# A change to a kernel

A Trainium2 kernel in raw Bass. Each change is traced through the code before it is run; then its result is given, and at the end why.

## The inputs

From the reference program:

~~~python
D_MODEL = 2048
BATCH = 1
SEQ = 256
DEPTH = 2
F32 = jnp.float32
ALPHA = (2.0 * DEPTH) ** 0.25
BETA = (8.0 * DEPTH) ** -0.25
RWKV_HEAD_DIM = 64
RWKV_DIM = D_MODEL // 2
RWKV_HEADS = RWKV_DIM // RWKV_HEAD_DIM
DECAY_LORA = 96
ICL_LORA = 96
GATE_LORA = 256
W_DECAY_SCALE = 0.606531
RWKV_GN_EPS = 64e-5
RWKV_SHIFT_COLS = 3 * RWKV_DIM + DECAY_LORA + ICL_LORA + GATE_LORA
GLA_HEADS = 4
GLA_VDIM = D_MODEL // 2
GLA_KDIM = GLA_VDIM // 2
GLA_DK = GLA_KDIM // GLA_HEADS
GLA_DV = GLA_VDIM // GLA_HEADS
GLA_GATE_LORA = 16
GLA_GATE_NORMALIZER = 16.0
GLA_CHUNK = 64
AB_IN = RWKV_SHIFT_COLS + 2 * GLA_KDIM + GLA_VDIM + GLA_GATE_LORA + GLA_VDIM
AB_OUT = RWKV_DIM + GLA_VDIM
DIFF_HEAD_DIM = 64
DIFF_V_DIM = 2 * DIFF_HEAD_DIM
DIFF_HEADS = D_MODEL // DIFF_V_DIM
DIFF_Q_DIM = DIFF_HEADS * 2 * DIFF_HEAD_DIM
DIFF_VDIM_TOT = DIFF_HEADS * DIFF_V_DIM
Q_BLOCK = 128
ROPE_THETA = 10000.0
D_FF = -(-(8 * D_MODEL) // (3 * 256)) * 256
N_EVEN = (DEPTH + 1) // 2
~~~

The reference program's inputs, by name, type and shape:

~~~text
x: float32 [1, 256, 2048]
c: float32 [1, 2048]
ada_w: float32 [2, 2, 2048, 6144]
ada_b: float32 [2, 2, 6144]
ln_g: float32 [2, 2, 2048]
ln_b: float32 [2, 2, 2048]
ffn_w_in: float32 [2, 2048, 11264]
ffn_w_out: float32 [2, 5632, 2048]
ab_w_in: float32 [1, 2048, 6608]
ab_w_out: float32 [1, 2048, 2048]
rwkv_mu: float32 [1, 3520]
rwkv_w0: float32 [1, 2, 1024]
rwkv_w_up: float32 [1, 2, 96, 1024]
rwkv_a0: float32 [1, 1024]
rwkv_a_up: float32 [1, 96, 1024]
rwkv_g_up: float32 [1, 256, 1024]
rwkv_k_k: float32 [1, 1024]
rwkv_k_a: float32 [1, 1024]
rwkv_r_k: float32 [1, 16, 64]
rwkv_gn_g: float32 [1, 1024]
rwkv_gn_b: float32 [1, 1024]
gla_gate_up: float32 [1, 2, 16, 512]
gla_gate_b: float32 [1, 2, 512]
gla_norm_g: float32 [1, 256]
diff_w_in: float32 [1, 2048, 6144]
diff_w_out: float32 [1, 2048, 2048]
diff_lambda: float32 [1, 4, 64]
diff_subln_g: float32 [1, 128]
~~~

## The kernel

This version passes the check below. Parts that the changes do not touch are left out, as marked.

~~~python
from contextlib import ExitStack
import numpy as np
import concourse.bass as bass
from concourse import mybir
ALU = mybir.AluOpType
ACT = mybir.ActivationFunctionType
F32 = mybir.dt.float32
F32R = mybir.dt.float32r
AX_X = mybir.AxisListType.X
P = 128
D = 2048
SEQ = 256
NT = SEQ // P
KT = D // P
W = 512
UK = 4
# ... lines 17 to 20 left out
PAIRS = RW // P
# ... lines 22 to 27 left out
GH = 4
DK = 128
DV = 256
# ... lines 31 to 94 left out
def build_trunk(nc, x_in, c_in, ada_w, ada_b, ln_g, ln_b, ffn_w_in, ffn_w_out, ab_w_in, ab_w_out,
# ... lines 96 to 98 left out
    with ExitStack() as ctx:
        def sb(name, shape, dt=F32, stack=ctx):
            return stack.enter_context(nc.sbuf_tensor("s_" + name, shape, dt))
        def sem(name):
            return ctx.enter_context(nc.semaphore(name))
# ... lines 104 to 126 left out
        ysum = sb("ysum", [P, NT, D], stack=r1)
# ... lines 128 to 136 left out
        wh = sb("wh", [P, 2, UK, W], F32R, stack=r2)
        wl = sb("wl", [P, 2, UK, W], F32R, stack=r2)
        hth = sb("hth", [P, KT, SEQ], F32R, stack=r2)
        htl = sb("htl", [P, KT, SEQ], F32R, stack=r2)
# ... lines 141 to 187 left out
        L_kdt = sb("L_kdt", [P, 2, 2, NT, P], stack=r2)
# ... lines 189 to 193 left out
        L_x = z[:, 0, 0:GH * 2 * SEQ].rearrange("p (h d t) -> p h d t", d=2, t=SEQ)
        L_b = z[:, 1, 0:GH * 2 * SEQ].rearrange("p (h d t) -> p h d t", d=2, t=SEQ)
        L_gg = L_e3[:, 2, 0]
        L_up = z[:, 0, GH * 2 * SEQ:Z_WD].rearrange("p (d n) -> p d n", d=2)
        L_kb = z[:, 0, GH * 2 * SEQ:Z_WD].rearrange("p (b d t) -> p b d t", b=2, t=SEQ)
        L_kd = z[:, 1, GH * 2 * SEQ:Z_WD].rearrange("p (b d t) -> p b d t", b=2, t=SEQ)
        L_att = adawf[:, 0:1024].rearrange("p (b d i n) -> p b d i n", b=2, d=2, n=P)
        L_S = adawf[:, 1024:2560].rearrange("p (d c n) -> p d c n", d=2, n=DV)
        L_o = adawf[:, 2560:3584].rearrange("p (b i n) -> p b i n", b=2, n=DV)
        L_sq = adawf[:, 3584:4096].rearrange("p (i n) -> p i n", n=DV)
# ... lines 204 to 218 left out
        pa = ctx.enter_context(nc.psum_tensor("pa", [P, 2, W], F32))
        pb = ctx.enter_context(nc.psum_tensor("pb", [P, 2, W], F32))
        py = ctx.enter_context(nc.psum_tensor("py", [P, 2, W], F32))
        pt = ctx.enter_context(nc.psum_tensor("pt", [P, 2, W], F32))
        L1, L2, ROWS = py[:, 0], pt[:, 0], pa[:, 0]
# ... lines 224 to 230 stand in the diff
        ones = cst[:, C_ONES:C_ONES + P]
        heads1 = cst[:, C_HEADS:C_HEADS + P]
        pair_mask = cst[:, C_LEVEL:C_LEVEL + 2 * CH].rearrange("p (d n) -> p d n", d=2)
        level_masks = cst[:, C_LEVEL + 2 * CH:C_LEVEL + 2 * CH + 8 * HB].rearrange("p (d l n) -> p d l n", d=2, l=4)
        eye2 = cst[:, C_I2:C_I2 + CH]
        eye4 = cst[:, C_FOLD:C_FOLD + HB]
        own_block = cst[:, C_OWN:C_OWN + CH]
# ... lines 238 to 257 left out
        OUT_UNITS = ((0, 0), (0, 1), (0, 2), (1, 0), (1, 1), (1, 2), (0, 3), (1, 3),
# ... lines 259 to 271 left out
        EARLY = sorted([(ABC * s + 2 + i, s + 1, i) for s in range(3) for i in range(8)]
# ... lines 273 to 290 left out
        lo_done = sem("lo_done")
        unit_done = sem("unit_done")
# ... lines 293 to 301 left out
        pa_done = sem("pa_done")
# ... lines 303 to 311 left out
        pa_free = sem("pa_free")
# ... lines 313 to 351 left out
        tail_done = sem("tail_done")
# ... lines 353 to 360 left out
        head_done = sem("head_done")
# ... lines 362 to 368 left out
        g_exps = sem("g_exps")
        g_prod = sem("g_prod")
        g_att = sem("g_att")
        g_kdt_done = sem("g_kdt_done")
        g_kdt = sem("g_kdt")
        g_attm = sem("g_attm")
        g_kv = sem("g_kv")
        g_states = sem("g_states")
        g_o = sem("g_o")
        g_sq = sem("g_sq")
        g_var = sem("g_var")
        g_rstd = sem("g_rstd")
        g_on = sem("g_on")
        g_oT = sem("g_oT")
        split_hi = sem("split_hi")
        split_lo = sem("split_lo")
# ... lines 385 to 436 left out
        def load_unit(sp, c, s, src, width=W, first=False):
            if not first:
                sp.wait_ge(lo_done, c * 4 + s + 1)
# ... lines 440 to 463 left out
        def high(act, c, s, width=W):
            act.wait_ge(raw_in[s], c * 16 + (16 * len(JOBS) + 16))
            act.wait_ge(unit_done, c * 4 + s + 1)
            act.activation(wh[:, s % 2, :, 0:width], raw[:, s, :, 0:width], ACT.Copy).then_inc(hi_done, 1)
        def low(dve, c, s, width=W):
            dve.wait_ge(hi_done, c * 4 + s + 1)
            dve.tensor_tensor(wl[:, s % 2, :, 0:width], raw[:, s, :, 0:width],
                              wh[:, s % 2, :, 0:width].bitcast(F32), ALU.subtract).then_inc(lo_done, 1)
        def low_first(dve, c, half):
            k = slice(2 * half, 2 * half + 2)
            dve.wait_ge(hi_done, c * 4 + 1)
            dve.tensor_tensor(wl[:, 0, k], raw[:, 0, k], wh[:, 0, k].bitcast(F32),
                              ALU.subtract).then_inc(lo_done if half else lo_first, 1)
# ... lines 477 to 521 left out
        def early_cols(pe, g):
            last = max(n for n in range(len(EARLY)) if EARLY[n][1] == g)
            pe.wait_ge(ada_step, JOB_STEPS + 2 * last + 2)
# ... lines 525 to 550 left out
        def rows_copy(act, m):
            act.wait_ge(rows_done, KT * m + KT)
            act.activation(wide[:, 0:W], ROWS, ACT.Copy).then_inc(rows_copied, 1)
# ... lines 554 to 581 left out
        def fold_cols(pe, g, n, bank=None):
# ... lines 583 to 586 left out
        def fold_store(dve, g, bank=None):
# ... lines 588 to 603 left out
        def cond_store(dve, j, bank=None):
# ... lines 605 to 609 left out
        def multiply(pe, c, s, lhs, bank, width=W, start=True, stop=True, tile0=None, k0=None,
                     free=None, groups=None, first=None, mid=None):
            if first is None:
                pe.wait_ge(lo_done, c * 4 + s + 5)
            hi, lo = lhs
            for i in range(NT):
                if free is not None:
                    pe.wait_ge(free[0], free[1] * 2 + 1 + i)
                for k in range(UK):
                    if first is not None and i == 0 and k == 0:
                        pe.wait_ge(lo_first, first)
                    if first is not None and i == 0 and k == 2:
                        pe.wait_ge(lo_done, c * 4 + s + 5)
                    if groups is not None and i == 0 and k % 2 == 0:
                        pe.wait_ge(h_lo, groups + k // 2 + 1)
                    kk = (k0 if k0 is not None else UK * s) + k
                    a_hi, a_lo = hi[:, kk, i * P:(i + 1) * P], lo[:, kk, i * P:(i + 1) * P]
                    w_hi, w_lo = wh[:, s % 2, k, 0:width], wl[:, s % 2, k, 0:width]
                    o = bank[:, i, 0:width]
                    pe.matmul(o, a_hi, w_hi, start=start and k == 0, stop=False)
                    pe.matmul(o, a_hi, w_lo, start=False, stop=False)
                    mm = pe.matmul(o, a_lo, w_hi, start=False, stop=stop and k == UK - 1)
                if i == 0 and tile0 is not None:
                    mm.then_inc(tile0, 1)
                if i == 0 and mid is not None:
                    mid()
            mm.then_inc(unit_done, 1)
        def project(pe, c, n, lhs, done, free, bank, width=W, call=None, between=None, ready=None, mid=None):
            for s in range(4):
                if ready is not None:
                    pe.wait_ge(ready, 2 * s + 2)
                multiply(pe, c, s, lhs, bank, width, start=(s == 0), stop=(s == 3), tile0=done if s == 3 else None,
                         free=(free, n) if s == 0 else None, groups=None if call is None else 8 * call + 2 * s,
                         first=call if s == 0 else None, mid=None if mid is None else lambda s=s: mid(s))
                if between is not None:
                    between(s)
# ... lines 646 to 661 left out
        def turn_project(pe, call, c, n):
            turn_pe(pe, call, range(0, 3))
            project(pe, c, n, (hth, htl), pa_done, pa_free, pa, call=call,
                    mid=lambda s: turn_pe(pe, call, (range(3, 4), range(4, 6), range(6, 8), ())[s]))
        def turn_act(act, call, c, groups=range(0, 8)):
            shift = small[:, 16:32] if call else ada[:, 0, 0:16]
            for g in groups:
# ... lines 669 to 679 left out
                act.activation(hth[:, k - 1], htmp[:, g % 2, 0], ACT.Copy).then_inc(h_hi, 1)
# ... lines 681 to 698 left out
        def turn_dve(dve, call, c, part=None):
# ... lines 700 to 715 left out
            def lower(g):
                dve.wait_ge(h_hi, call * 8 + g + 1)
                dve.tensor_tensor(htl[:, 2 * g:2 * g + 2, :], htmp[:, g % 2],
                                  hth[:, 2 * g:2 * g + 2, :].bitcast(F32), ALU.subtract).then_inc(h_lo, 1)
# ... lines 720 to 747 left out
        def split_act(act, call):
            for g in range(KT // 2):
                act.activation(hth[:, 2 * g:2 * g + 2], xf[:, 2 * g:2 * g + 2], ACT.Copy).then_inc(split_hi, 1)
        def split_dve(dve, call):
            for g in range(KT // 2):
                dve.wait_ge(split_hi, call * 8 + g + 1)
                dve.tensor_tensor(htl[:, 2 * g:2 * g + 2], xf[:, 2 * g:2 * g + 2],
                                  hth[:, 2 * g:2 * g + 2].bitcast(F32), ALU.subtract).then_inc(split_lo, 1)
        def gate_pe(pe, n, g, bank, late=False):
            if g == 0 and n == 0:
                pe.wait_ge(ada_out, len(JOBS) + 5)
            elif g == 0:
                pe.wait_ge(ada_out, FIRST_JOBS + 3 * n + 1)
            if late:
                pe.wait_ge(gate_out, n * 4)
            elif n * 4 + g >= 2:
                pe.wait_ge(gate_out, n * 4 + g - 1)
            for m in range(4):
                k = 32 + 4 * g + m
                mm = pe.matmul(bank[:, m * P:(m + 1) * P], ada[:, n, k:k + 1].to_broadcast((P, P)), ident,
                               start=True, stop=True)
            mm.then_inc(gate_mm, 1)
        def gate_act(act, n, g, bank):
            act.wait_ge(gate_mm, n * 4 + g + 1)
            act.activation(gate_bc[:, g * W:(g + 1) * W], bank, ACT.Copy, bias=1.0).then_inc(gate_out, 1)
# ... lines 773 to 794 left out
        def end_last(dve, i, bank, free, scale):
            cols = slice(3 * W, 4 * W)
            dve.tensor_tensor(ysum[:, i, cols], bank, gate_bc[:, cols], ALU.mult).then_inc(free, 1)
# ... lines 798 to 815 left out
        def end_pool(pool, n, between=None):
            pool.wait_ge(ln_in, n * 32 + 32)
            quarters = [(i, slice(q * W, (q + 1) * W)) for q in range(4) for i in range(NT)]
            for m, (i, cols) in enumerate(quarters):
                if m == 0:
                    pool.wait_ge(h_lo, 8 * n + (12 if between is not None else 16))
                    pool.sem_inc(passed, 1)
                elif between is not None and m in (4, 6):
# ... lines 824 to 827 left out
            if between is not None:
# ... lines 829 to 831 left out
                between()
# ... lines 833 to 836 left out
        def out_sp(sp, c0, wv, first=0):
            for q in range(first, 4):
                for s in range(4):
                    load_unit(sp, c0 + q, s, wv[s, :, :, q * W:(q + 1) * W])
        def out_act(act, c0, n0, n, ahead=0):
            end_load(act, n)
            for q in range(4):
                for s in range(4):
# ... lines 845 to 854 stand in the diff
        def out_dve(dve, c0, n0, n, ahead=0):
            for q in range(4):
                for s in range(4):
                    if q or s >= ahead:
                        low(dve, c0 + q, s)
                    if q and s == 2:
                        if n == 0:
                            dve.wait_ge(x_in_sem, 32)
                        dve.wait_ge(pa_free, 2 + 2 * (n0 + q))
                        end_block(dve, n, q - 1)
            dve.wait_ge(pa_done, n0 + 4)
# ... lines 866 to 882 stand in the diff
            t1, t2 = A_tmp[:, 0], A_tmp[:, 1]
            def wave(at):
                return cst[:, at:at + 32 * NT].rearrange("p (i f) -> p i f", f=32).unsqueeze(2).to_broadcast((P, NT, 4, 32))
            pool.tensor_tensor(t1, x1, wave(C_SIN), ALU.mult)
# ... lines 887 to 894 left out
        def at_pair_bank(m):
            return pb[:, m % 2]
        def ffn_sp(sp, c0, layer, u0, groups):
            w_in = ffn_w_in[layer].rearrange("(s i p) (h g w) -> h g s p i w", p=P, i=UK, h=2, w=W)
            w_out = ffn_w_out[layer].rearrange("(g i p) (q w) -> g q p i w", p=P, i=UK, w=W)
            for n in range(8):
                load_unit(sp, c0 + n // 4, n % 4, w_in[n // 4, 0, n % 4])
# ... lines 902 to 905 left out
            def step(g):
                for n in range(8):
                    load_unit(sp, g * 3 + (c0 - 1) + n // 4, n % 4, w_in[n // 4, bass.ds(g, 1), n % 4])
                    if g <= 2 * groups and n:
                        part(g, n - 1)
                for q in range(4):
                    load_unit(sp, g * 3 + (c0 + 1), q, w_out[bass.ds(g - 1, 1), q])
# ... lines 913 to 918 left out
        def ffn_act(act, c0, f, n_pa, n):
            def gate_up(c, g, first=False):
# ... lines 921 to 925 left out
                act.wait_ge(pa_done, g + (n_pa - f + 1))
                act.activation(gu[:, 0], pa[:, 0], ACT.Silu).then_inc(pa_free, 1)
                high(act, c + 1, 1)
                act.wait_ge(unit_done, c * 4 + 6)
                act.activation(gu[:, 1], pa[:, 1], ACT.Silu).then_inc(pa_free, 1)
                high(act, c + 1, 2)
                high(act, c + 1, 3)
            def turned(g, to=guh):
                act.wait_ge(gu_turned, g + 1)
                act.activation(to[:, 0:2].rearrange("p k t -> p (k t)"), pt[:, 0], ACT.Copy)
                act.activation(to[:, 2:4].rearrange("p k t -> p (k t)"), pb[:, 0], ACT.Copy).then_inc(guh_ready, 1)
# ... lines 937 to 957 left out
        def ffn_dve(dve, c0, f, u0, n_end, p0):
            def product(i, c, g):
                if i == 0:
                    dve.wait_ge(pb_done, g + 1)
                    dve.wait_ge(pa_free, 2 * g + 2 * (n_of[f] - f) + 3)
                else:
                    dve.wait_ge(unit_done, c * 4 + 10)
                    dve.wait_ge(pa_free, 2 * g + 2 * (n_of[f] - f) + 4)
                dve.tensor_tensor(gu[:, i], gu[:, i], pb[:, i], ALU.mult).then_inc(pb_free, 1)
            def add(c, q, u):
                for i in range(NT):
                    if i == 0:
                        dve.wait_ge(py_done, u + 1)
                    else:
                        dve.wait_ge(unit_done, c * 4 + q + 3)
                    y = ysum[:, i, q * W:(q + 1) * W]
                    dve.tensor_tensor(y, y, py[:, i], ALU.add).then_inc(py_free, 1)
# ... lines 975 to 1042 left out
            dve.wait_ge(unit_done, (c0 + 32) * 4 + 6)
            end_last(dve, 1, py[:, 1], py_free, 1.0)
        def ffn_pe(pe, c0, f, u0, n, p0):
# ... lines 1046 to 1070 left out
            def last(q):
                if q == 0:
                    turn(f + FG - 1)
                if q == 2:
                    pe.wait_ge(ada_out, FIRST_JOBS + (10 if f else 7))
                    pe.wait_ge(pa_free, 2 + 2 * (n_of[f] + FG))
                    for g in range(4):
                        gate_pe(pe, n, g, late_gates[g], late=True)
# ... lines 1079 to 1120 left out
        def _(sp):
# ... lines 1122 to 1146 left out
            sp.wait_ge(tail_done, PAIRS)
# ... lines 1148 to 1175 left out
        def _(pool):
            pool.memset(rows[:], 0.0).then_inc(rows_zero, 1)
            pool.wait_ge(unit_done, 2 + 4 * ABC)
# ... lines 1179 to 1216 left out
            def gla_norm(h):
                pool.wait_ge(g_sq, h + 1)
                if h:
                    pool.wait_ge(g_on, h)
# ... lines 1221 to 1227 left out
            pool.memset(ysum[:], 0.0).then_inc(ysum_zero, 1)
# ... lines 1229 to 1237 left out
            def turned_block(b, between=None):
                pool.wait_ge(pa_free, 2 + 2 * (17 + FG + b + 1))
# ... lines 1240 to 1257 left out
            pool.memset(ysum[:], 0.0).then_inc(ysum_zero, 1)
            end_norm(pool, 3)
        @block.scalar
        def _(act):
            act.wait_ge(tab_turned, 1)
            act.activation(tab[:], pa[:, 0, 0:T_N], ACT.Copy).then_inc(tab_copied, 1)
# ... lines 1264 to 1275 left out
            for q in range(FIRST_UNITS):
# ... lines 1277 to 1281 left out
                act.activation(part, bank, ACT.Copy).then_inc(z0_out, 1)
                if ABC <= q + 2 < FIRST_UNITS:
                    part, bank = front_part(q + 2)
                    act.wait_ge(z0_out, q + 1)
                    act.activation(bank, part, ACT.Copy).then_inc(z0_seeded, 1)
                if q + 2 < FIRST_UNITS:
                    rounded(q + 2)
                if s == 0:
                    act.wait_ge(unit_done, q + 3)
                    act.activation(z[:, 1, c * W:c * W + width_of(c)], first_bank(q)[:, 1, 0:width_of(c)],
                                   ACT.Copy).then_inc(z1_out, 1)
# ... lines 1293 to 1295 left out
            act.activation(R_pad[:, 2:4, 1:1 + SEQ], py[:, 1].rearrange("p (j t) -> p j t", t=SEQ),
                           ACT.Copy).then_inc(lora_padded, 1)
# ... lines 1298 to 1327 left out
            def rates(n):
# ... lines 1329 to 1331 left out
                if n > 3:
                    act.wait_ge(tail_done, n - 3)
                act.activation(R_lw[:, 2], P1[:, 0:SEQ], ACT.Sigmoid, bias=tab[:, T_A0 + n:T_A0 + n + 1])
                act.activation(R_g[:, n % 4], P1[:, SEQ:W], ACT.Copy).then_inc(up_act, 1)
# ... lines 1336 to 1346 left out
            def exps(n):
# ... lines 1348 to 1356 left out
                act.activation(R_dec[:, n % 3, ::-1, 1], e1_at[:, 1, :, 0], ACT.Copy).then_inc(exps_ready, 1)
            def turned_ab(t, part):
                act.wait_ge(ab_turned, 2 * t + part + 1)
                bank = (P2, P3)[part]
                act.activation(R_AT[:, t % 2, part * NCH:(part + 1) * NCH].rearrange("p u s n -> p (u s n)"), bank,
                               ACT.Copy).then_inc(abt_ready, 1)
            def turned_v(t):
                act.wait_ge(v_turned, t + 1)
                act.activation(R_VV[:, t % 2].rearrange("p c n -> p (c n)"), P1[:, 0:SEQ], ACT.Copy).then_inc(uv_ready, 1)
            def level_v(t, lv):
                act.wait_ge(v_done, 4 * t + lv)
                act.activation(flat(R_V), L2V, ACT.Copy).then_inc(vc_ready, 1)
            def seed(n):
                act.wait_ge(first_ready, n + 1)
                act.wait_ge(vc_ready, 4 * n)
                act.activation(L2V, flat(R_V), ACT.Copy).then_inc(v_seeded, 1)
# ... lines 1373 to 1380 left out
            def chain_x(c, i):
                act.wait_ge(x_done, 4 * c + i + 1)
                act.activation(flat(R_X), C1[:, 0:2 * CH], ACT.Copy).then_inc(xs_ready, 1)
            def chain_u(c, i):
                act.wait_ge(u_done, 4 * c + i + 1)
                act.activation(R_U[:, i:NU - i:NU - 1 - 2 * i], C1[:, 2 * CH:4 * CH].rearrange("p (d n) -> p d n", n=CH),
                               ACT.Copy, scale=-1.0).then_inc(u_ready, 1)
            def output(c):
# ... lines 1389 to 1391 left out
                act.activation(flat(R_y), C1[:, SEQ:W], ACT.Copy).then_inc(y_ready, 1)
            def gla_gate_act():
                act.wait_ge(gg_turned, 1)
                act.activation(L_gg[0:GLORA], P1[0:GLORA, 0:SEQ], ACT.Copy).then_inc(gg_ready, 1)
# ... lines 1396 to 1402 left out
            def gla_qk(h):
# ... lines 1404 to 1406 left out
                act.activation(L_qk[:, h].rearrange("p j t -> p (j t)"), G_qk[h], ACT.Copy).then_inc(g_qk, 1)
            def gla_exps(h):
                act.wait_ge(g_logs, h // 2 + 1)
                act.wait_ge(g_logit, GH)
# ... lines 1411 to 1413 left out
                        end = c * CH + (CH - 1 if d == 0 else 0)
                        act.activation(L_e3[:, h, d, c * CH:(c + 1) * CH], L_b[:, h, d, c * CH:(c + 1) * CH], ACT.Exp,
                                       scale=-1.0, bias=L_b[:, h, d, end:end + 1])
                act.drain()
# ... lines 1418 to 1424 stand in the diff
                    act.wait_ge(g_rstd, h)
                for i in range(NT):
                    act.activation(L_sq[:, i], G_out[h % 2][:, i * DV:(i + 1) * DV], ACT.Square,
                                   accum_out=small[:, 28 + i:29 + i])
                act.drain().then_inc(g_sq, 1)
            def gla_head(h):
                act.wait_ge(g_oT, h + 1)
                for j in range(2):
                    ins = act.activation(xf[:, 8 + 2 * h + j], G_turn[:, j * SEQ:(j + 1) * SEQ], ACT.Identity,
                                         scale=tab[:, T_NG + j:T_NG + j + 1])
                ins.then_inc(head_done, 1)
            def split_high(g):
                if g >= 4:
                    act.wait_ge(head_done, g - 3)
                elif g == 0:
                    act.wait_ge(tail_done, PAIRS)
                act.activation(hth[:, 2 * g:2 * g + 2], xf[:, 2 * g:2 * g + 2], ACT.Copy).then_inc(split_hi, 1)
# ... lines 1442 to 1444 left out
            for t in range(-2, PAIRS + 1):
# ... lines 1446 to 1522 left out
                    gla_qk(0)
                    gla_qk(1)
                if t == PAIRS:
                    gla_exps(2)
# ... lines 1527 to 1532 stand in the diff
                if front and n:
                    seed(n)
# ... lines 1535 to 1561 stand in the diff
            ffn_act(act, C_FFN0, 0, 17, 1)
            high(act, C_DIFF, 0)
            high(act, C_DIFF, 1)
            turn_act(act, 2, C_DIFF)
            act.wait_ge(x_ready, 8)
            act.dma_start(A_lam[0:1, 0:256], diff_lambda.rearrange("a b n -> a (b n)")).then_inc(lam_in, 16)
            def evicted(b, i):
                if i == 0:
                    act.wait_ge(pa_done, 17 + FG + b + 1)
# ... lines 1571 to 1574 left out
                else:
                    act.wait_ge(unit_done, 4 * C_DIFF + 4 * b + 6)
                act.activation(qkv[:, i, b * W:(b + 1) * W], pa[:, i], ACT.Copy).then_inc(pa_free, 1)
            def out_evicted(q, i):
                last = max(o for o in range(16) if OUT_UNITS[o][0] == q)
                if i == 0:
                    act.wait_ge(pa_done, 17 + FG + 12 + q + 1)
                else:
                    act.wait_ge(unit_done, 4 * C_OUT1 + last + 3)
                act.activation(ysum[:, i, q * W:(q + 1) * W], (py if q == 1 else pa)[:, i], ACT.Copy).then_inc(pa_free, 1)
            def turned_qk(h):
# ... lines 1586 to 1588 left out
                act.activation(A_qkT[:, h % 2].rearrange("p j t -> p (j t)"), pt[:, 0], ACT.Copy).then_inc(at_T, 1)
# ... lines 1590 to 1599 left out
            def turned_p(m):
# ... lines 1601 to 1604 left out
                act.activation(A_pT[:, 1].rearrange("p k t -> p (k t)"), at_pair_bank(m), ACT.Copy).then_inc(at_pT, 1)
# ... lines 1606 to 1614 left out
            def high_group(g):
# ... lines 1616 to 1618 left out
                act.activation(hth[:, 4 * g:4 * g + 4].rearrange("p j (i t) -> p j i t", t=P), src, ACT.Copy).then_inc(at_hi, 1)
# ... lines 1620 to 1660 left out
        def _(dve):
            dve.sem_inc(lo_done, 4)
# ... lines 1663 to 1680 left out
            def summed(q):
                c = block_of(q)[0]
                cols = slice(c * W, c * W + width_of(c))
                dve.wait_ge(unit_done, q + 3)
# ... lines 1685 to 1825 left out
            def normed(c):
                dve.wait_ge(ys_rstd, c + 1)
                for k in range(NCH):
                    ins = dve.tensor_scalar(R_yn[:, k], R_y[:, k], R_mv[:, k, 0:1], small[:, 24 + k:25 + k],
                                            ALU.subtract, ALU.mult)
                ins.then_inc(ybd_ready, 1)
            def finish(c):
                dve.wait_ge(yt_done, c + 1)
                dve.scalar_tensor_tensor(R_bonus[:, c % 3], (C2 if c == PAIRS - 1 else P3)[:, SEQ:W], tab[:, T_GNG + c:T_GNG + c + 1], R_bonus[:, c % 3],
                                         ALU.mult, ALU.add)
                dve.drain()
                dve.scalar_tensor_tensor(xf[:, c], R_bonus[:, c % 3], tab[:, T_GNB + c:T_GNB + c + 1], R_g[:, c % 4],
                                         ALU.add, ALU.mult).then_inc(tail_done, 1)
# ... lines 1839 to 1861 left out
            def prods(h):
                dve.wait_ge(g_qk, h + 1)
                dve.wait_ge(g_exps, h + 1)
                if h == 0:
                    dve.wait_ge(v_turned, PAIRS)
                if h >= 2:
                    dve.wait_ge(g_o, h - 1)
                q2 = L_qk[:, h, 0:1].to_broadcast((P, 2, SEQ))
                k2 = L_qk[:, h, 1:2].to_broadcast((P, 2, SEQ))
                dve.scalar_tensor_tensor(L_qb[:, h % 2], q2, float(DK) ** -0.5, L_e1[:, h], ALU.mult, ALU.mult)
                dve.tensor_tensor(L_kb[:, h % 2], k2, L_b[:, h], ALU.mult)
                dve.tensor_tensor(L_kd[:, h % 2], k2, L_e3[:, h], ALU.mult).then_inc(g_prod, 1)
            def attended(h):
                dve.wait_ge(g_att, h + 1)
                for d in range(2):
                    mask = cst[:, C_GLA + d * P:C_GLA + (d + 1) * P].unsqueeze(1).to_broadcast((P, NT, P))
                    ins = dve.scalar_tensor_tensor(L_att[:, h % 2, d],
                                                   G_att[:, d * SEQ:(d + 1) * SEQ].rearrange("p (i n) -> p i n", n=P), 3e38,
                                                   mask, ALU.min, ALU.mult)
                ins.then_inc(g_attm, 1)
            def states(h):
                dve.wait_ge(g_kv, h + 1)
                if h:
                    dve.wait_ge(g_o, h)
                for i in range(NCH - 1):
                    for d in range(2):
                        c = i if d == 0 else NCH - 1 - i
                        end = c * CH + (CH - 1 if d == 0 else 0)
                        if i == 0:
                            dve.tensor_copy(L_S[:, d, 0], G_kv[d, c])
                        else:
                            dve.scalar_tensor_tensor(L_S[:, d, i], L_S[:, d, i - 1], L_e1[:, h, d, end:end + 1],
                                                     G_kv[d, c], ALU.mult, ALU.add)
                    if i < NCH - 2:
                        dve.drain()
                dve.drain().then_inc(g_states, 1)
            def gated(h):
                dve.wait_ge(g_rstd, h + 1)
                if h == 0:
                    dve.wait_ge(og_ready, 2)
                for i in range(NT):
                    at = Z_OG + h * DV
                    ins = dve.scalar_tensor_tensor(L_o[:, h % 2, i], G_out[h % 2][:, i * DV:(i + 1) * DV], small[:, 32 + i:33 + i],
                                                   z[:, i, at:at + DV], ALU.mult, ALU.mult)
                ins.then_inc(g_on, 1)
            def split_low(g):
                dve.wait_ge(split_hi, g + 1)
                dve.tensor_tensor(htl[:, 2 * g:2 * g + 2], xf[:, 2 * g:2 * g + 2],
                                  hth[:, 2 * g:2 * g + 2].bitcast(F32), ALU.subtract).then_inc(split_lo, 1)
            for t in range(-2, PAIRS + 2):
# ... lines 1912 to 1978 left out
                if t == PAIRS:
                    attended(0)
                    prods(1)
                    states(0)
                if t == PAIRS - 1:
# ... lines 1984 to 2012 stand in the diff
            end_dve(dve, 1)
            turn_dve(dve, 2, C_DIFF)
            def lam_products():
                dve.wait_ge(lam_in, 16)
# ... lines 2017 to 2026 left out
            def lam_everywhere():
                dve.wait_ge(lam_mm, 1)
                dve.tensor_copy(small[:, 74:75], pb[:, 1, 0:1])
                dve.tensor_scalar(small[:, 75:76], tab[:, T_SUB:T_SUB + 1], 1.0 - LAMBDA_INIT, None, ALU.mult)
                dve.drain()
            def maxima(h):
                dve.wait_ge(at_scores, h + 1)
                for c in range(2):
                    dve.tensor_reduce(A_s[:, h, 2 * c:2 * c + 2], py[:, c].rearrange("p (i k) -> p i k", k=SEQ), AX_X, ALU.max)
# ... lines 2036 to 2051 left out
            def normed(m):
                dve.wait_ge(at_rstd, m + 1)
                for n in range(2):
                    h = 2 * m + n
                    for i in range(NT):
                        at = (n * NT + i) * P
                        ins = dve.tensor_scalar(qkv[:, i, head_cols(0, h)], at_pair_bank(m)[:, at:at + P],
                                                A_s[:, h, 18 + i:19 + i], None, ALU.mult)
                ins.then_inc(at_on, 1)
# ... lines 2061 to 2077 left out
            for w in range(3, UNITS + 16):
# ... lines 2079 to 2115 left out
                if o in (9, 11, 14):
                    q = {9: 0, 11: 1, 14: 2}[o]
                    dve.wait_ge(pa_free, 2 + 2 * (17 + FG + 12 + q + 1))
                    end_block(dve, 2, q)
            dve.wait_ge(pa_done, 17 + FG + 12 + 4)
            end_last(dve, 0, pa[:, 0], pa_free, ALPHA)
            dve.wait_ge(unit_done, (C_OUT1 + 4) * 4 + 2)
# ... lines 2123 to 2146 left out
        def _(pe):
            pe.sem_inc(unit_done, 2)
            pe.sem_inc(pa_free, 2)
# ... lines 2150 to 2159 left out
            def first_unit(q):
                c, s = block_of(q)
                bank, width = (pa, pb)[q % 2], width_of(c)
                pe.wait_ge(lo_done, q + 5)
                if q % ABC == 0:
                    pe.wait_ge(h_lo, 2 * s + 2)
                for i in range(NT):
# ... lines 2167 to 2172 left out
                    for k in range(UK):
                        a_hi, a_lo = hth[:, UK * s + k, i * P:(i + 1) * P], htl[:, UK * s + k, i * P:(i + 1) * P]
# ... lines 2175 to 2179 left out
                    mm.then_inc(unit_done if i else in_done, 1)
# ... lines 2181 to 2192 left out
            pe.sem_inc(pa_done, ABC)
            pe.sem_inc(pa_free, 2 * ABC)
# ... lines 2195 to 2233 left out
            def head_sums(n, c):
# ... lines 2235 to 2239 left out
                if c >= 0:
                    pe.wait_ge(ybd_ready, c + 1)
                    if c:
                        pe.wait_ge(tail_done, c)
# ... lines 2244 to 2275 left out
            def turn_ab(t, part):
                pe.wait_ge(g_ready, 4 * t + 3)
                if part:
                    if t + 1 < PAIRS:
                        pe.wait_ge(ss_clamped, t + 2)
                    if t > 1:
                        pe.wait_ge(tail_done, t - 1)
# ... lines 2283 to 2406 left out
            def gla_turn(h):
# ... lines 2408 to 2415 left out
                for j in range(2):
                    for i in range(NT):
                        at = Z_Q + (j * GH + h) * DK
                        mm = pe.transpose(G_qk[h][:, j * SEQ + i * P:j * SEQ + (i + 1) * P], z[:, i, at:at + DK], ident)
                mm.then_inc(g_turned, 1)
            def gla_scores(h):
                pe.wait_ge(g_prod, h + 1)
                if h:
                    pe.wait_ge(g_attm, h)
                else:
                    pe.wait_ge(g_qk, 3)
                for d in range(2):
                    for i in range(NT):
                        ts_ = slice(i * P, (i + 1) * P)
                        mm = pe.matmul(G_att[:, (d * NT + i) * P:(d * NT + i + 1) * P], L_kb[:, h % 2, d, ts_],
                                       L_qb[:, h % 2, d, ts_], start=True, stop=True)
# ... lines 2432 to 2449 stand in the diff
                    at = Z_V + h * DV
                    mm = pe.matmul(bank, L_kdt[r, h % 2, d, c // 2], z[r, c // 2, at:at + DV], start=True, stop=True)
                mm.then_inc(g_kv, 1)
            def gla_inner(h):
                pe.wait_ge(g_attm, h + 1)
                if h == 0:
                    pe.wait_ge(uv_ready, PAIRS)
                elif h == 1:
                    pe.wait_ge(y_ready, PAIRS)
                else:
                    pe.wait_ge(g_on, h - 1)
                at = Z_V + h * DV
                for i in range(NT):
                    for d in range(2):
                        pe.matmul(G_out[h % 2][:, i * DV:(i + 1) * DV], L_att[:, h % 2, d, i], z[:, i, at:at + DV],
                                  start=(i == 0 and d == 0), stop=True, skip_group_check=True)
            def gla_cross(h):
                pe.wait_ge(g_states, h + 1)
                for d in range(2):
                    for i in range(1, NCH):
                        c = i if d == 0 else NCH - 1 - i
                        mm = pe.matmul(G_out[h % 2][c % 2 * CH:c % 2 * CH + CH, c // 2 * DV:c // 2 * DV + DV],
                                       L_qb[:, h % 2, d, c * CH:(c + 1) * CH], L_S[:, d, i - 1], start=False, stop=True,
                                       skip_group_check=True)
                mm.then_inc(g_o, 1)
            def gla_turn_out(h):
                pe.wait_ge(g_on, h + 1)
                if h == 0:
                    pe.wait_ge(tail_done, PAIRS)
                else:
                    pe.wait_ge(head_done, h)
                for j in range(2):
                    for i in range(NT):
                        mm = pe.transpose(G_turn[:, j * SEQ + i * P:j * SEQ + (i + 1) * P],
                                          L_o[:, h % 2, i, j * P:(j + 1) * P], ident)
                mm.then_inc(g_oT, 1)
            def rows_at(t, at):
# ... lines 2487 to 2492 left out
                    if at == 3:
                        rows_turn(pe, 1)
                    mine = (at,) if at < ROWS_IN[t] else ()
                else:
# ... lines 2497 to 2502 stand in the diff
                lev, chain, front = 0 <= t < PAIRS, 0 <= c < PAIRS, 0 <= n < PAIRS
                if lev:
                    level_q(t, 1)
                if chain:
# ... lines 2507 to 2565 left out
                if gla:
                    pe.wait_ge(g_logit, GH)
# ... lines 2568 to 2583 left out
                if t == PAIRS:
                    gla_kv(0)
# ... lines 2586 to 2611 left out
                    rows_at(t, 3)
                if n == 0:
                    first(n)
            for h in range(GH):
                if h:
# ... lines 2617 to 2633 stand in the diff
            turn_project(pe, 2, C_DIFF, 17 + FG)
            def turn_qk(h):
                pe.wait_ge(at_rot, 2 * (2 * (h // 4) + 1) + h % 4 // 2 + 1)
                if h:
                    pe.wait_ge(at_T, h)
                for j in range(2):
                    for i in range(NT):
                        mm = pe.transpose(pt[:, 0, j * SEQ + i * P:j * SEQ + (i + 1) * P], qkv[:, i, head_cols(j, h)], ident)
                mm.then_inc(at_turned, 1)
            def scores(h):
# ... lines 2644 to 2646 left out
                for c in range(2):
                    r = slice(c * 64, c * 64 + 64)
                    for i in range(NT):
                        mm = pe.matmul(py[:, c, i * SEQ:(i + 1) * SEQ], A_qkT[r, h % 2, 0, i * P:(i + 1) * P],
                                       A_qkT[r, h % 2, 1], start=True, stop=True)
                mm.then_inc(at_scores, 1)
            def turn_p(m):
# ... lines 2654 to 2660 left out
                for n, bank in enumerate((pt[:, 1], at_pair_bank(m))):
# ... lines 2662 to 2666 left out
            def outputs(m):
                b = BLOCKS.index((2, m // 2))
                pe.wait_ge(at_pT, m + 1)
                pe.wait_ge(pa_free, 2 + 2 * (17 + FG + b + 1))
# ... lines 2671 to 2684 left out
            def slot(u):
# ... lines 2686 to 2697 left out
                if u == 7:
                    pe.wait_ge(lam_prod, 2)
                    pe.matmul(pb[:, 1, 0:1], ones[0:1, :], A_lam[0:1, 261:262], start=True, stop=True).then_inc(lam_mm, 1)
# ... lines 2701 to 2706 left out
            for b in range(1, len(BLOCKS)):
                project(pe, b + C_DIFF, b + (17 + FG), (hth, htl), pa_done, pa_free, pa,
                        between=lambda s, b=b: slot(4 * b + s))
            for o, (q, s) in enumerate(OUT_UNITS):
# ... lines 2711 to 2715 left out
                multiply(pe, C_OUT1 + o // 4, o % 4, (hth, htl), py if q == 1 else pa, start=(s == 0), stop=(s == 3),
                         tile0=pa_done if s == 3 else None, k0=UK * s, free=(pa_free, n) if s == 0 and q != 1 else None)
# ... lines 2718 to 2738 left out
~~~

## The check

Each version is built for the chip and then run in the instruction-level simulator with its race detector on. The run must end, and the outputs must be finite and agree with the reference within bounds. A version can fail by a data race, a semaphore race, a deadlock, NaN or inf, wrong values, a read of memory that it has not written, or a refusal by the build. The simulator fills memory that was never written with NaN and refuses most reads of bytes that still belong to an earlier tile.

## Change 1, to the kernel above

~~~diff
--- before.py
+++ after.py
@@ -224,7 +224,7 @@
         C1, C2 = pb[:, 0], pb[:, 1]
         P1, P2, P3 = py[:, 1], pt[:, 1], pa[:, 1]
         G_gate, G_qk = (P2, P1, P3, P2), (L2, L1, L2, P2)
-        G_att, G_kdt, G_out, G_turn = py[:, 0], pa[:, 0], (py[:, 1], pb[:, 0]), pb[:, 1]
+        G_att, G_kdt, G_out, G_turn = py[:, 0], pa[:, :, DV:2 * DV], (py[:, 1], pb[:, 0]), pb[:, 1]
         G_kv = {(0, 0): pt[:, 0, 0:DV], (0, 2): pt[:, 0, DV:2 * DV], (0, 1): pt[:, 1, 0:DV], (1, 3): pt[:, 1, DV:2 * DV],
                 (1, 2): pa[:, 0, 0:DV], (1, 1): pa[:, 1, 0:DV]}
         ident = cst[:, C_ID:C_ID + P]
@@ -845,10 +845,11 @@
                     if q or s >= ahead:
                         high(act, c0 + q, s)
                     if q and s == 0:
+                        bank = pa if q > 1 else py
                         act.wait_ge(pa_done, n0 + q)
-                        act.activation(ysum[:, 0, (q - 1) * W:q * W], pa[:, 0], ACT.Copy).then_inc(pa_free, 1)
+                        act.activation(ysum[:, 0, (q - 1) * W:q * W], bank[:, 0], ACT.Copy).then_inc(pa_free, 1)
                         act.wait_ge(unit_done, (c0 + q) * 4 + 2)
-                        act.activation(ysum[:, 1, (q - 1) * W:q * W], pa[:, 1], ACT.Copy).then_inc(pa_free, 1)
+                        act.activation(ysum[:, 1, (q - 1) * W:q * W], bank[:, 1], ACT.Copy).then_inc(pa_free, 1)
                     g = 4 * q + s - 3
                     if 0 <= g < 4:
                         gate_act(act, n, g, pb[:, g % 2])
@@ -866,17 +867,20 @@
             end_last(dve, 0, pa[:, 0], pa_free, ALPHA)
             dve.wait_ge(unit_done, (c0 + 4) * 4 + 2)
             end_last(dve, 1, pa[:, 1], pa_free, ALPHA)
-        def out_pe(pe, c0, n0, n, ready=None, last=None):
-            def between(q, s):
-                if last is not None and q == 0 and s == 0:
-                    last()
-                if last is not None and q == 0 and s == 2:
-                    pe.wait_ge(head_done, GH)
-                if 0 <= 4 * q + s - 1 < 4:
-                    gate_pe(pe, n, 4 * q + s - 1, pb[:, (s - 1) % 2])
+        def out_pe(pe, c0, n0, n, last):
             for q in range(4):
-                project(pe, c0 + q, n0 + q, (hth, htl), pa_done, pa_free, pa, ready=None if q else ready,
-                        between=lambda s, q=q: between(q, s))
+                for s in range(4):
+                    if q == 0 and s == 0:
+                        continue
+                    if q == 0:
+                        pe.wait_ge(split_lo, 2 * s + 2)
+                    multiply(pe, c0 + q, s, (hth, htl), pa if q else py, start=(s == 0), stop=(s == 3),
+                             tile0=pa_done if s == 3 else None, free=(pa_free, n0 + q) if s == 0 and q > 1 else None,
+                             mid=last if (q, s) == (0, 1) else None)
+                    if (q, s) == (0, 2):
+                        pe.wait_ge(head_done, GH)
+                    if 0 <= 4 * q + s - 1 < 4:
+                        gate_pe(pe, n, 4 * q + s - 1, pb[:, (s - 1) % 2])
         def rotate(pool, b, half):
             x = qkv[:, :, b * W + half * 2 * P:b * W + (half + 1) * 2 * P].rearrange("p i (n c f) -> p i n c f", c=2, f=32)
             x1, x2 = x[:, :, :, 0], x[:, :, :, 1]
@@ -1418,7 +1422,7 @@
                 act.activation(L_b[:, h], L_b[:, h], ACT.Exp, scale=-1.0).then_inc(g_exps, 1)
             def gla_kdt(h):
                 act.wait_ge(g_kdt_done, h + 1)
-                act.activation(L_kdt[:, h % 2].rearrange("p d i n -> p (d i n)"), G_kdt, ACT.Copy).then_inc(g_kdt, 1)
+                act.activation(L_kdt[:, h % 2].rearrange("p d i n -> p d (i n)"), G_kdt, ACT.Copy).then_inc(g_kdt, 1)
             def gla_squares(h):
                 act.wait_ge(g_o, h + 1)
                 if h:
@@ -1527,6 +1531,7 @@
                 if chain:
                     output(c)
                 if t == PAIRS:
+                    gla_kdt(1)
                     gla_exps(3)
                 if m < PAIRS:
                     z_copy(m)
@@ -1535,27 +1540,32 @@
                 if m < PAIRS:
                     z_own(m)
                     decays(m)
-            for h in range(GH):
-                gla_squares(h)
-                if h + 1 < GH:
-                    gla_kdt(h + 1)
-                if h:
-                    gla_head(h - 1)
-                if h and h < GH - 1:
-                    split_high(2 * h - 2)
-                    split_high(2 * h - 1)
-                if h == GH - 2:
-                    split_high(4)
-                    act.wait_ge(g_prod, GH)
-                    high(act, 13, 0)
+            gla_squares(0)
+            gla_kdt(2)
+            gla_squares(1)
+            split_high(0)
+            split_high(1)
+            gla_head(0)
+            gla_kdt(3)
+            act.wait_ge(g_prod, GH)
+            high(act, 13, 0)
+            gla_squares(2)
+            gla_head(1)
+            for g in range(2, 5):
+                split_high(g)
+            act.wait_ge(g_o, GH)
+            high(act, 13, 1)
+            gla_squares(3)
             split_high(5)
+            gla_head(2)
             split_high(6)
-            high(act, 13, 1)
+            high(act, 13, 2)
             gla_head(GH - 1)
             split_high(7)
+            high(act, 13, 3)
             act.wait_ge(split_lo, 8)
             act.dma_start(xt[:], x_in[0].rearrange("(i p) d -> p i d", p=P)).then_inc(x_in_sem, 16)
-            out_act(act, 13, 13, 0, ahead=2)
+            out_act(act, 13, 13, 0, ahead=4)
             high(act, C_FFN0, 0)
             high(act, C_FFN0, 1)
             turn_act(act, 1, C_FFN0)
@@ -1984,29 +1994,33 @@
                     rows_store(dve, 1)
                 if chain:
                     moments(c)
-            for h in range(GH):
-                if h:
-                    states(h)
-                if h == 1:
-                    finish(PAIRS - 1)
-                if h == GH - 1:
-                    low(dve, 13, 0)
-                if h + 1 < GH:
-                    attended(h + 1)
-                if h == 0:
-                    normed(PAIRS - 1)
-                if h + 2 < GH:
-                    prods(h + 2)
-                if h == GH - 2:
-                    for g in range(4):
-                        split_low(g)
-                gated(h)
+            attended(1)
+            normed(PAIRS - 1)
+            prods(2)
+            states(1)
+            finish(PAIRS - 1)
+            attended(2)
+            gated(0)
+            prods(3)
+            states(2)
+            attended(3)
+            gated(1)
+            split_low(0)
+            split_low(1)
+            states(3)
+            low(dve, 13, 0)
+            gated(2)
+            split_low(2)
+            split_low(3)
+            low(dve, 13, 1)
             split_low(4)
             split_low(5)
+            gated(3)
             split_low(6)
-            low(dve, 13, 1)
+            low(dve, 13, 2)
             split_low(7)
-            out_dve(dve, 13, 13, 0, ahead=2)
+            low(dve, 13, 3)
+            out_dve(dve, 13, 13, 0, ahead=4)
             end_dve(dve, 0)
             turn_dve(dve, 1, C_FFN0)
             ffn_dve(dve, C_FFN0, 0, 0, 1, 48)
@@ -2432,18 +2446,20 @@
                 mm.then_inc(g_att, 1)
             def gla_turn_k(h):
                 if h:
-                    pe.wait_ge(g_states, h)
+                    pe.wait_ge(g_kdt, h)
                 else:
                     pe.wait_ge(rows_out, 2)
+                    pe.wait_ge(tail_done, PAIRS - 1)
                 for d in range(2):
                     for i in range(NT):
-                        mm = pe.transpose(G_kdt[:, (d * NT + i) * P:(d * NT + i + 1) * P],
+                        mm = pe.transpose(G_kdt[:, d, i * P:(i + 1) * P],
                                           L_kd[:, h % 2, d, i * P:(i + 1) * P], ident)
                 mm.then_inc(g_kdt_done, 1)
             def gla_kv(h):
                 if h == 0:
                     pe.wait_ge(g_qk, GH)
-                    pe.wait_ge(tail_done, PAIRS - 1)
+                else:
+                    pe.wait_ge(g_states, h)
                 pe.wait_ge(g_kdt, h + 1)
                 for (d, c), bank in G_kv.items():
                     r = slice(c % 2 * CH, c % 2 * CH + CH)
@@ -2497,6 +2513,17 @@
                     mine = (at,)
                 for i in mine:
                     row_products(pe, b + i)
+            def first_out(i):
+                if i == 0:
+                    pe.wait_ge(split_lo, 2)
+                    pe.wait_ge(lo_done, 13 * 4 + 5)
+                for k in range(UK):
+                    a_hi, a_lo = hth[:, k, i * P:(i + 1) * P], htl[:, k, i * P:(i + 1) * P]
+                    pe.matmul(py[:, i], a_hi, wh[:, 0, k], start=k == 0, stop=False)
+                    pe.matmul(py[:, i], a_hi, wl[:, 0, k], start=False, stop=False)
+                    mm = pe.matmul(py[:, i], a_lo, wh[:, 0, k], start=False, stop=False)
+                if i:
+                    mm.then_inc(unit_done, 1)
             for t in range(-2, PAIRS + 1):
                 gla = t == PAIRS - 1
                 c, n, m = t - 1, t + 1, t + 2
@@ -2617,17 +2644,20 @@
                     gla_inner(h)
                 if h + 1 < GH:
                     gla_scores(h + 1)
+                    gla_turn_k(h + 1)
                 gla_cross(h)
                 if h + 1 < GH:
-                    gla_turn_k(h + 1)
-                if h:
+                    gla_kv(h + 1)
+                if h and h + 1 < GH:
                     gla_turn_out(h - 1)
-                if h + 1 < GH:
-                    gla_kv(h + 1)
                 if h == 0:
                     head_sums(PAIRS + 2, PAIRS - 1)
-            pe.wait_ge(tail_done, PAIRS)
-            out_pe(pe, 13, 13, 0, ready=split_lo, last=lambda: gla_turn_out(GH - 1))
+            pe.wait_ge(g_attm, GH)
+            first_out(0)
+            gla_turn_out(GH - 2)
+            pe.wait_ge(g_on, GH - 1)
+            first_out(1)
+            out_pe(pe, 13, 13, 0, last=lambda: gla_turn_out(GH - 1))
             pe.sem_inc(pb_free, 2)
             pe.sem_inc(py_free, 2)
             ffn_pe(pe, C_FFN0, 0, 0, 1, 48)
~~~

### Trace

1. Hunks in order.
- `G_kdt` goes from bank `pa[:, 0]` to columns 256..511 of both `pa` banks.
- `out_act` evicts q=0 from `py` and later q from `pa`.
- `out_pe` is rewritten: q=0 goes to `py`, q≥1 to `pa`, unit (0,0) is skipped, and `mid=last` is given at (0,1).
- `gla_kdt` rearranges its output to [P,2,256].
- The ACT and DVE tails are reordered, with `gla_kdt(1)` moved into t == PAIRS and `ahead=4`.
- `gla_turn_k(h)` waits `g_kdt, h` instead of `g_states, h`. `tail_done` moves from `gla_kv(0)` to `gla_turn_k(0)`, and `gla_kv(h)` gains `g_states, h`.
- `first_out` does unit (13,0) into `py`.
- The PE loop is reordered, with `gla_turn_k(h+1)` before `gla_cross(h)`.

2. Shapes. `pa[:, :, 256:512]` is [128,2,256], and `G_kdt[:, d, i*P:(i+1)*P]` takes 128 columns for i = 0, 1. The destination "p d (i n)" is [128,2,256]. ScalarE may read fp32 PSUM. Each transpose stays in one bank, so the operands are legal.

3. Who else uses the `pa` banks at that time? `G_kv` puts (1,2) at `pa[:, 0, 0:DV]` and (1,1) at `pa[:, 1, 0:DV]`. The bytes are disjoint from `G_kdt`, but the banks and all four quadrants are the same. The Trainium skill's PSUM page says two engines on one bank × quadrant collide even at disjoint columns, reads against reads included. An order by bank is therefore needed between `states(h)` on DVE and both `gla_turn_k(h+1)` on PE and `gla_kdt(h+1)` on ACT.

4. Trip h=0 on PE: `gla_inner(0)` waits g_attm ≥ 1 and uv_ready. `gla_scores(1)` waits g_prod ≥ 2 and g_attm ≥ 1. `gla_turn_k(1)` waits g_kdt ≥ 1. Only afterwards does `gla_cross(0)` wait g_states ≥ 1.
DVE at t == PAIRS issues `attended(0)`, `prods(1)`, `states(0)`. The increments that release PE (g_attm 1, g_prod 2) come before `states(0)`. Within `states(0)`, i=1, d=1 gives c=2 and reads `pa[:, 0, 0:256]`; i=2, d=1 gives c=1 and reads `pa[:, 1, 0:256]`. Nothing printed makes `turn_k(1)` wait for those reads. `uv_ready` comes from ACT's `turned_v` and does not depend on `states(0)`.

5. Could a middle trip be ordered by another path? For h=1, DVE runs `prods(2)`, `states(1)`, `finish`, `attended(2)`. PE runs `inner(1)` (g_attm 2, y_ready), `scores(2)` (g_prod 3, g_attm 2) and `turn_k(2)` (g_kdt 2). Both g_attm 2 and g_prod 3 precede `states(1)` in DVE order. `states(1)` waits g_kv 2, which PE gave at the end of trip 0. The two are free to overlap.
For h=2, `turn_k(3)` needs g_prod 4, g_attm 3 and g_kdt 3, and all can be met before `states(2)` ends. The removed `pe.wait_ge(g_states, h)` had closed this, and its replacement in `gla_kv` comes after the transposes.

6. The ACT side has the same gap. `gla_kdt(1)` waits only g_kdt_done 2, then reads both `pa` banks. `states(0)` may be reading columns 0..255 of them. A read against a read still collides by the rule of step 3.

7. `gla_turn_k(0)`: `P3` is `pa[:, 1]`, and `finish(c)` for c < PAIRS-1 reads `P3[:, SEQ:W]`. The added `tail_done, PAIRS - 1` covers that. `rows_out, 2` covers `ROWS` in `pa[:, 0]`. The lines for other users of P3 are left out.

8. Is `gla_kv(h+1)` safe? It waits g_states h+1, so DVE has finished with the old values, and g_kdt h+2, so ACT has left the bank. `L_kdt` and `L_kd` alternate. `prods(h+2)` waits g_o h+1, given by `cross(h)`, which follows `turn_k(h)`. These orders hold.

9. `first_out` banks. `py[:, 0]` is `G_att`; `g_attm, GH` closes the last read. `py[:, 1]` is `G_out[0]`, last used by h=2; `g_on, GH - 1` means `gated(2)` is done. `start=k == 0` opens each bank once, and unit (0,1) continues with start=False. lo_done ≥ 57 matches `low(dve, 13, 0)`, since `low` c,s brings the count to c*4+s+5.

10. `pb` use: `mid=last` waits g_on 4 after tile 0 of (0,1), so `pb[:, 0]` (`G_out[1]`) is free when gate 0 follows. Gate 1 to `pb[:, 1]` follows `head_done, GH`.

11. `pa_free`: q=2 has n=15 and waits 31+i. After n=13 the count is 30, and the evictions of q=1 give 31 and 32, so each bank waits for its own. q=1 needs no free wait: `gla_cross(3)` had g_states 4, and `gla_kv(3)` had g_kdt 4. DVE's `pa_free, 2 + 2 * (n0 + q)` still sees the right evictions.

12. Deadlock test of the tail. ACT `high(13,2)` waits unit_done 55, given by `first_out(1)`. That needs g_on 3; `gated(2)` needs g_rstd 3, and `gla_squares(2)` is already issued. `high(13,3)` waits 56, given by (0,1), which needs split_lo 4, lo_done 58, g_on 4 and head_done 3. `gated(3)` follows `gla_squares(3)`, and `gla_head(2)` is earlier on ACT. `gla_kdt(3)` sits after `gla_head(0)`, whose g_oT 1 comes in PE trip 1, before `gla_turn_k(3)`. No cycle appears. `L_o` slot 0 is rewritten by `gated(2)` after g_o 3, and `turn_out(0)` precedes `cross(2)` on PE.

13. Weighing: counts, values and progress all appear sound. The unclosed place is the shared `pa` banks, where PE transposes and the ACT copy for head h+1 lack an order against DVE's `states(h)`. The bytes do not overlap, so numbers in a simulator would likely stay right; a check by bank should report the conflict first, at `turn_k(1)` or `gla_kdt(1)` beside `states(0)`. The remaining doubt is whether the detector works by bank for this pair. The forecast is a data race of the PSUM bank kind.

Verdict before the run: it fails with a data race (chance of passing: 35 in 100).

### Result

The version failed with a data race.

~~~text
PsumBankConflict: PSUM bank conflict (core 0): PE WRITE(pa) and the earlier DVE READ(pa) both use PSUM bank 0, partitions 0-31, and nothing orders them: the earlier instruction is DVE instruction #701 and engine PE is only synchronized with DVE instructions through #697.
Prior Instruction I-5448 : DVE TensorScalarPtr out=[dt.float32@s_adaw_set+2048:[[4096, 128], [1, 256]]] in=[dt.float32@s_adaw_set+1792:[[4096, 128], [1, 256]], dt.float32@s_z_set+384:[[13216, 128], [1, 1]], dt.float32@pa_set:[[1024, 128], [1, 256]]] op0=AluOpType.mult reverse0=False op1=AluOpType.add reverse1=False apply_transpose=False is_tensor_scalar_addr=False is_scalar_tensor_tensor=True is_tensor_tensor_scan=False negate_second_output=False 
Current Instruction I-13159 :  PE Matmult wait:S[g_kdt]>=1 out=[dt.float32@pa_set+256:[[1024, 128], [1, 128]]] in=[dt.float32@s_cst_set:[[1920, 128], [1, 128]], dt.float32@s_z_set+9168:[[13216, 128], [1, 128]]] start_tensor_calc=True stop_tensor_calc=True is_transpose=True tile_size=(128, 128) tile_position=(0, 0) 
~~~

## Trying a fix

Step 4 found it: DVE #701 is the i=1, d=1 instruction of `states(0)`, and I-13159 is in `gla_turn_k(1)`, whose own wait is on `g_kdt` alone. Restoring `g_states, h` there also orders `gla_kdt`, and covers the later heads of step 5 alike.

~~~diff
--- before.py
+++ after.py
@@ -2447,5 +2447,5 @@
             def gla_turn_k(h):
                 if h:
-                    pe.wait_ge(g_kdt, h)
+                    pe.wait_ge(g_states, h)
                 else:
                     pe.wait_ge(rows_out, 2)
~~~

`g_states` rises on the drain that ends `states(h)`, so every `pa` read precedes the next transposes, and `g_kdt_done` carries that order to ACT. The dropped `g_kdt` count was already awaited in `gla_kv(h - 1)`. `states(h)` needs `g_kv` and `g_o` counts from earlier on PE, and `gla_cross(h)` waits for the same value, so no cycle arises. The risk is a second fault in the reordered tail or in left-out aliases. Chance of passing: 82 in 100.

The patched version passed the check.

The run confirms that the `g_states` wait in `gla_turn_k` closes the reported conflict; the patched version was not run on a chip. It cures the fault: the DVE reads and the next transposes share banks, so the order is owed. It gives up the overlap of `gla_turn_k(h + 1)` with `states(h)`. The `g_states` wait in `gla_kv(h)` repeats the one that `gla_cross(h - 1)` makes just before it, as it already did in change 1, and could go. That the `gla_kdt` pairing raced too was not tested alone.

## Why change 1 failed

The deciding rule is on the Trainium skill's PSUM page: two engines owe each other an order per bank and quadrant, even at disjoint columns. Before the change, two waits for the same `g_states` count gave that order for bank 0: the one in `gla_cross(h)`, which stood ahead of `gla_turn_k(h + 1)`, and the one in `gla_turn_k` itself. The change moved `gla_turn_k(h + 1)` ahead of `gla_cross(h)` and also dropped its own wait, so neither was left.

A chip would be harmed when the accesses overlap: the page gives error 1004 and wrong reads (not run).

The trace in hindsight. The forecast was right. Step 4 decided it by naming the pair that the message prints. One detail of it is false: it puts `gla_inner(0)` in trip h=0 of the PE loop, but there `gla_inner(h)` stands under `if h:`, so the call for head 0 is not in that trip. The verdict does not rest on it, since `gla_scores(1)` and `gla_turn_k(1)` still precede the `g_states` wait of `gla_cross(0)`.

The result settles the doubt in step 13: the detector works by bank for a PE write beside a DVE read with disjoint bytes. The overlaps of step 5 for later heads and the ACT read in step 6 follow from the code but were not reported. The patched version still shares the banks and orders these accesses through `g_states` and `g_kdt_done`. Step 7 rests partly on left-out users of `P3` and of `rows_out`. It says that the lines for the other users of `P3` are left out, but one of them, the copy in `turned_ab` for part 1, is printed; its calls are left out. The findings of steps 8 to 12 on the tail fit the patched version, which keeps those lines and passed.

To carry over. When a PSUM scratch view moves into a bank that another engine still reads or writes, or an access moves ahead of a wait that guarded such a bank, list every engine's accesses by bank and quadrant. For each pair of accesses by two engines in one bank and quadrant, find the semaphores that order it, directly or through a third engine; disjoint columns do not help.
